# A change to a kernel

A Trainium2 kernel in raw Bass. Each change is traced through the code before it is run; then its result is given, and at the end why.

## The inputs

From the reference program:

~~~python
D_MODEL = 1024
BATCH = 1
SEQ = 512
DEPTH = 2
DEC_BATCH = 1
DEC_SEQ = 64
PAST_LEN = 1024
CHUNK = 64
N_A = DEPTH // 2
N_B = DEPTH - N_A
GROUP = 16
N_GROUPS = D_MODEL // GROUP
P_STATE = 64
HEAD_DIM = 64
V_DIM = 2 * HEAD_DIM
N_HEADS = D_MODEL // V_DIM
D_FF = ((8 * D_MODEL // 3 + 127) // 128) * 128
ROPE_THETA = 10000.0
Q_BLOCK = 128
ALPHA = (2 * DEPTH) ** 0.25
BETA = (8 * DEPTH) ** -0.25
LN_EPS = 1e-5
RMS_EPS = 1e-5
kernel_name = 'yoco_s5_diffattn_streaming_step'
~~~

The reference program's inputs, by name, type and shape:

~~~text
x_prompt: float32 [1, 512, 1024]
x_sample: float32 [1, 64, 1024]
cache_k: float32 [1, 1024, 8, 2, 64]
cache_v: float32 [1, 1024, 8, 128]
state_ssm_re: float32 [1, 1, 64, 64]
state_ssm_im: float32 [1, 1, 64, 64]
ln_g: float32 [2, 3, 1024]
ln_b: float32 [2, 3, 1024]
ffn_w_in: float32 [2, 2, 1024, 5632]
ffn_w_out: float32 [2, 2, 2816, 1024]
ssm_a_re: float32 [1, 64, 64]
ssm_a_im: float32 [1, 64, 64]
ssm_log_dt: float32 [1, 64]
ssm_b_re: float32 [1, 64, 64, 16]
ssm_b_im: float32 [1, 64, 64, 16]
ssm_c_re: float32 [1, 64, 16, 64]
ssm_c_im: float32 [1, 64, 16, 64]
ssm_d: float32 [1, 1024]
ssm_w_glu: float32 [1, 1024, 2048]
attn_w_q: float32 [1, 1024, 1024]
attn_w_kv: float32 [1024, 2048]
attn_lam: float32 [1, 4, 64]
attn_subln_g: float32 [1, 128]
attn_w_o: float32 [1, 1024, 1024]
~~~

## The kernel

This version passes the check below. Parts that the changes do not touch are left out, as marked.

~~~python
import math
from contextlib import ExitStack
import numpy as np
import concourse.bass as bass
from concourse import mybir
F32 = mybir.dt.float32
F32R = mybir.dt.float32r
I32 = mybir.dt.int32
ALU = mybir.AluOpType
ACT = mybir.ActivationFunctionType
AX = mybir.AxisListType
P = 128
D = 1024
DT = D // P
SEQ, DEC, PAST = 512, 64, 1024
T = SEQ + DEC
DEPTH = 2
FF = ((8 * D // 3 + 127) // 128) * 128
FT = FF // P
CHUNK = 64
HD, NH = 64, 8
GROUPS, GC, PS = 64, 16, 64
NPAIR = GROUPS // 2
ALPHA = (2 * DEPTH) ** 0.25
LN_EPS = RMS_EPS = 1e-5
SCALE = HD ** -0.5
TT = [(i * P, min(P, T - i * P)) for i in range(5)]
CS = (slice(0, 2 * P), slice(2 * P, T))
NT = (2 * P, T - 2 * P)
# ... lines 30 to 32 left out
GB = 16
NGRP = (NT[0] // (BLK * GB), NT[1] // (BLK * GB))
NBLK = (NT[0] // BLK, NT[1] // BLK)
# ... lines 36 to 39 left out
FIRST, ROWS = {}, []
# ... lines 41 to 72 left out
X_IN, X_GELU, X_LN1, X_LN2, X_LN3, X_ATT, X_LN4 = (8 * i for i in range(7))
# ... lines 74 to 86 left out
def wait(eng, sem, value):
    if value > 0:
        eng.wait_ge(sem, value)
# ... lines 90 to 99 left out
    for _ in range(steps):
# ... lines 101 to 110 left out
def idle(steps):
    for _ in range(steps):
        yield
# ... lines 114 to 116 left out
def finish(beside):
    if beside is not None:
        for _ in beside:
            pass
def build(nc, x_prompt, x_sample, cache_k, cache_v, state_re, state_im, ln_g, ln_b, w_in, w_out,
# ... lines 122 to 125 left out
    with ctx:
        def sem(name):
            return ctx.enter_context(nc.semaphore(name))
        start = (nc.sbuf_base + 31) // 32 * 32
        room = nc.sbuf_usable_end - start - 64
        ctx.enter_context(nc.sbuf_tensor("slab", [P, room], mybir.dt.uint8))
        class Map:
            def __init__(self, at):
                self.at = at
            def __call__(self, name, shape, dt=F32):
                size = 4 * int(np.prod(shape[1:]))
                t = nc.alloc_sbuf_tensor_at(name, shape, dt, offset=self.at)
                self.at += (size + 31) // 32 * 32
                assert self.at <= start + room, (name, self.at - start, room)
                return t
        keep = Map(start)
        r = keep("r", [P, DT, T])
        x_at = keep.at
        xh = [keep(f"xh{h}", [P, DT, NT[h]], F32R) for h in range(2)]
        xl_at = keep.at
        xl = [keep(f"xl{h}", [P, DT, NT[h]], F32R) for h in range(2)]
        x_end = keep.at
# ... lines 148 to 152 left out
        ident = keep("ident", [P, P])
        vec = keep("vec", [P, P])
        small = keep("small", [P, 16])
# ... lines 156 to 161 left out
        ln_end = keep.at
        sil = keep("sil", [P, NMAX])
        hf = keep("hf", [P, NMAX])
        h_at = keep.at
# ... lines 166 to 197 left out
        xtok += [gm(f"xtok{i}", [P, D]) for i in TILES_OF[1]]
        sm = Map(s5_at)
# ... lines 200 to 207 left out
        sa = [nc.alloc_sbuf_tensor_at(f"sa{h}", [P, 4 * NT[h]], F32,
                                      offset=x_at + 4 * DT * (h * NT[0]) + 16 * NT[h]) for h in range(2)]
        sb2 = [nc.alloc_sbuf_tensor_at(f"sb{h}", [P, 4 * NT[h]], F32,
                                       offset=xl_at + 4 * DT * (h * NT[0]) + 16 * NT[h]) for h in range(2)]
# ... lines 212 to 218 stand in the diff
        vT = vm("vT", [P, NH, T])
        vm = Map(km.at - 4 * NH * T)
        ktok = [vm(f"ktok{s}", [P, D]) for s in range(2)]
# ... lines 222 to 228 stand in the diff
        ov = [cm(f"ov{s}", [DEC, P]) for s in range(2)]
        otok = Map(h_at)("otok", [P, 5, D])
# ... lines 231 to 251 stand in the diff
        ps = ctx.enter_context(nc.psum_tensor("tile_ps", [P, PSS, 512], F32))
        misc = ctx.enter_context(nc.psum_tensor("misc", [P, 4, 512], F32))
        mflat = misc[:].rearrange("p b n -> p (b n)")
        scr_w = nc.dram_tensor("scr_w", [DT, P, 2 * 4 * P], F32).ap()
# ... lines 256 to 264 left out
        xh_ready = [sem(f"xh_ready{h}") for h in range(2)]
        x_ready = [sem(f"x_ready{h}") for h in range(2)]
# ... lines 267 to 295 left out
        def link(eng, ins):
            steps[0] += 1
            ins.then_inc(step_, 1)
            eng.wait_ge(step_, steps[0])
# ... lines 300 to 316 left out
        def sp_plain(sp, key, view, count, after=None):
# ... lines 318 to 326 left out
        def act_hi(act, n):
            if n < N_TILES:
# ... lines 329 to 331 left out
                nc.scalar.copy(wh[n % WS][:, 0:k, :], raw[n % RAWS][:, 0:k, :]).then_inc(w_hi, 1)
        def dve_lo(dve, n):
            if n < N_TILES:
                k = ROWS[n]
                dve.wait_ge(w_hi, n + 1)
                nc.vector.tensor_tensor(wl[n % WS][:, 0:k, :], raw[n % RAWS][:, 0:k, :],
                                        wh[n % WS][:, 0:k, :].bitcast(F32), ALU.subtract).then_inc(w_lo, 1)
# ... lines 339 to 341 left out
        def pe_tile(pe, n, h, hi, lo, ready=None, have=0):
# ... lines 343 to 345 left out
            for kk in range(ROWS[n]):
                if ready is not None:
                    pe.wait_ge(ready, have + kk + 1)
                xa, xb = hi[:, kk, 0:NT[h]], lo[:, kk, 0:NT[h]]
                nc.tensor.matmul(o, wh[w][:, kk, :], xa, start=kk == 0, stop=False)
                nc.tensor.matmul(o, wh[w][:, kk, :], xb, start=False, stop=False)
                mm = nc.tensor.matmul(o, wl[w][:, kk, :], xa, start=False, stop=kk == ROWS[n] - 1)
            mm.then_inc(tile_done, 1)
        def bank(n, h):
            return ps[:, n % PSS, 0:NT[h]]
        def pe_plain(pe, key, h, count, have, beside=None):
            for i in range(count):
                pe_tile(pe, FIRST[key] + i, h, xh[h], xl[h], None if i else x_ready[h], have)
                step(beside)
        def pe_in(pe, f, h, p, beside=None):
# ... lines 361 to 363 left out
        def pe_out(pe, f, h, p, beside=None):
# ... lines 365 to 367 left out
        def act_in(act, f, h, p, beside=None):
            N = NT[h]
            for i in range(PARTS[p]):
# ... lines 371 to 378 left out
                nc.scalar.copy(hh[:, i, 0:N], hf[:, 0:N]).then_inc(hh_ready, 1)
                step(beside)
        def act_out(act, f, h, p, beside=None):
            act_prepare(act, ("out", f, h, p), DT, beside)
        def act_prepare(act, key, count, beside):
            for i in range(count):
                act_hi(act, FIRST[key] + i + WS)
                step(beside)
        def dve_in(dve, f, h, p, beside=None):
# ... lines 388 to 399 left out
        def dve_out(dve, f, h, p, beside=None):
            dve_add(dve, ("out", f, h, p), h, 1.0 if p else ALPHA, beside)
        def dve_add(dve, key, h, alpha, beside=None):
            for d in range(DT):
                n = FIRST[key] + d
                dve.wait_ge(tile_done, n + 1)
                nc.vector.scalar_tensor_tensor(out=r[:, d, CS[h]], in0=r[:, d, CS[h]], scalar=alpha, in1=bank(n, h),
                                               op0=ALU.mult, op1=ALU.add).then_inc(drained[n % PSS], 1)
                dve_lo(dve, n + WS)
                step(beside)
# ... lines 410 to 419 left out
        def pool_in(pool, f, h, p, beside=None):
# ... lines 421 to 429 left out
        def pool_out(pool, f, h, p, beside=None):
# ... lines 431 to 458 left out
            def square(d):
                act.wait_ge(ln_cent, 8 * e + d + 1)
                if d > 2:
                    act.wait_ge(ln_zq, 7 * e + max(1, d - 3))
                nc.scalar.activation(sq[d % 3][:, 0:N], r[:, d, CS[h]], ACT.Square).then_inc(ln_sq, 1)
# ... lines 464 to 716 left out
        def v_cmul(dve, orr, oi, ar, ai, br, bi, t0, t1, by=1):
# ... lines 718 to 968 left out
        INPUTS = 4
# ... lines 970 to 1151 left out
        def pool_s5(pool, h):
            at = 0
            for grp in range(2):
                yield from idle(outputs_at(h, grp) + 11 - at)
                at = outputs_at(h, grp) + 13
# ... lines 1157 to 1163 left out
        def pe_s5(pe, h):
            n = NBLK[h]
            yield from idle(INPUTS)
            for dt in range(DT):
# ... lines 1168 to 1177 left out
                for ri in range(2):
                    for q in range(4):
                        mm = nc.tensor.matmul(misc[:, 2 * s + ri, q * n:(q + 1) * n], wt2[s][:, ri, q, :],
# ... lines 1181 to 1183 left out
            at = INPUTS + 2 * DT
            for grp in range(2):
                yield from idle(outputs_at(h, grp) - at)
                at = outputs_at(h, grp) + 4
# ... lines 1188 to 1192 left out
                for d in range(4):
                    pe.wait_ge(s_bl[d], 32 * (2 * h + grp + 1))
                    for q in range(4):
# ... lines 1196 to 1198 left out
                        for ri in range(2):
                            mm = nc.tensor.matmul(o.rearrange("p (g i) -> p g i", i=GB), cp2[d][:, ri, q, :],
# ... lines 1201 to 1205 left out
            if h:
# ... lines 1207 to 1209 left out
                for k in range(4):
                    nc.tensor.transpose(misc[0:NPAIR, 0, k * P:(k + 1) * P], hlast[:, k % 2, k // 2, :],
                                        ident[:]).then_inc(s_st, 1)
            yield
        def act_glu(act, h, beside=None):
            for d in range(DT):
# ... lines 1216 to 1218 left out
                nc.scalar.activation(sil[:, 0:NT[h]], bank(n, h), ACT.Sigmoid).then_inc(drained[n % PSS], 1)
# ... lines 1220 to 1223 left out
        def dve_glu(dve, h, beside=None):
# ... lines 1225 to 1241 left out
        def pool_glu(pool, h, beside=None):
# ... lines 1243 to 1248 left out
        s_rope = sem("heads_rotated")
# ... lines 1250 to 1254 left out
        def act_rope(act, key, h, done, beside=None):
            for j in range(NH):
                n = FIRST[key] + j
                act.wait_ge(tile_done, n + 1)
                wait(act, s_rope, done + j)
                for a, b in ((0, 32), (32, 0), (64, 96), (96, 64)):
                    nc.scalar.copy(sil[a:a + 32, 0:NT[h]], ps[b:b + 32, n % PSS, 0:NT[h]]).then_inc(s_swap, 1)
                act_hi(act, n + WS)
                step(beside)
        def dve_rope(dve, key, h, done, dst, beside=None):
            N = NT[h]
            dve.wait_ge(s_cs, 32)
            for j in range(NH):
# ... lines 1268 to 1271 left out
                nc.vector.tensor_tensor(sil[:, 0:N], sil[:, 0:N], sinT[:, CS[h]], ALU.mult).then_inc(s_rot, 1)
                dve.wait_ge(drained[n % PSS], n // PSS + 1)
                dve.wait_ge(s_rot, done + j + 1)
                nc.vector.tensor_tensor(dst[:, j, CS[h]], hf[:, 0:N], sil[:, 0:N], ALU.add).then_inc(s_rope, 1)
                dve_lo(dve, n + WS)
                dve.wait_ge(s_rope, done + j + 1)
                step(beside)
        def act_v(act, h, beside=None):
            for j in range(NH):
                n = FIRST["kv", h] + NH + j
                act.wait_ge(tile_done, n + 1)
                nc.scalar.copy(vT[:, j, CS[h]], bank(n, h)).then_inc(drained[n % PSS], 1)
                act_hi(act, n + WS)
                step(beside)
        def dve_v(dve, h, beside=None):
# ... lines 1287 to 1289 left out
        def pe_kv_rows(pe):
            for i, (t0, n) in enumerate(TT):
                wait(pe, s_kc, i)
                if i == 0:
                    pe.wait_ge(s_rope, 2 * NH)
                for j in range(NH):
                    mm = nc.tensor.transpose(mflat[0:n, j * P:(j + 1) * P], kT[:, j, t0:t0 + n], ident[:])
                mm.then_inc(s_kvt, 1)
# ... lines 1298 to 1302 left out
                for j in range(NH):
                    mm = nc.tensor.transpose(mflat[0:n, 1024 + j * P:1024 + (j + 1) * P], vT[:, j, t0:t0 + n],
                                             ident[:])
                mm.then_inc(s_kvt, 1)
                yield from idle(3)
        def act_kv_rows(act):
            for i, (t0, n) in enumerate(TT):
# ... lines 1310 to 1312 left out
                nc.scalar.copy(ktok[i % 2][0:n, :], mflat[0:n, 0:1024]).then_inc(s_kc, 1)
# ... lines 1314 to 1322 left out
        def dve_kv_rows(dve):
            nc.vector.memset(vtok[DEC:P, 4, :], 0.0)
            for i, (t0, n) in enumerate(TT):
                yield from idle(2)
                dve.wait_ge(s_kvt, 2 * i + 2)
                nc.vector.tensor_copy(vtok[0:n, i, :], mflat[0:n, 1024:2048]).then_inc(s_vc, 1)
                yield from idle(2)
        ITEMS = 4 * NH
        psb = ps[:].rearrange("p (b m) n -> p b m n", b=2)
        s_qs = sem("queries_staged")
        s_sc = sem("scores")
        s_max = sem("maxima")
        s_exp = sem("exponentials")
# ... lines 1336 to 1338 left out
        s_o = sem("pv_done")
        s_oe = sem("o_copied")
        s_zq = sem("qs_cleared")
        v_mx = sem("v_stats")
        z_qs = sem("sample_queries_staged")
        z_kt = sem("cached_k_transposed")
        z_ktc = sem("cached_k_copied")
        z_sc = sem("sample_scores")
        z_own = sem("sample_own_scores")
# ... lines 1348 to 1357 left out
        z_fin = sem("sample_heads")
        s_sq = sem("squared_outputs")
        s_nq = sem("squared_norms")
        s_ck = [sem(f"cached_k_loaded{s}") for s in range(2)]
# ... lines 1362 to 1379 stand in the diff
            for b in range(2):
# ... lines 1381 to 1386 stand in the diff
                wait(pool, s_sc, it - 1)
# ... lines 1388 to 1409 stand in the diff
            if it == 0:
                pe.wait_ge(s_kc, 5)
                pe.wait_ge(s_vc, 5)
            pe.wait_ge(s_qs, 2 * it + 2)
            if 2 <= it < 4:
                for n in range(FIRST["o", 0] - PSS + 2 * b, FIRST["o", 0] - PSS + 2 * b + 2):
                    pe.wait_ge(drained[n % PSS], n // PSS + 1)
            wait(pe, s_exp, 2 * it - 2)
            kn = (i + 1) * P
            for m in range(2):
                o = bank_pair(it)[:, m]
                nc.tensor.matmul(o[:, 0:kn], qs[b][:, m, :], head(kT, h, slice(0, kn)), start=True, stop=False)
                mm = nc.tensor.matmul(o[:, kn - CHUNK:kn], mask_q, mask_k, start=False, stop=True)
            mm.then_inc(s_sc, 1)
        def pe_attn_start(pe):
            yield from idle(4)
            for it in range(2):
                pe_scores(pe, it)
                yield
        def dve_attn_start(dve):
# ... lines 1430 to 1433 left out
            dve_combine(dve, 0)
# ... lines 1435 to 1440 left out
        def pe_attn(pe):
            def transposes(i, h, b, it):
                pe.wait_ge(s_pr, it + 1)
                wait(pe, s_ptc, it - 1)
                for kt in range(i + 1):
                    mm = nc.tensor.transpose(misc[:, b, kt * P:(kt + 1) * P], ex[b][:, 0, kt * P:(kt + 1) * P],
                                             ident[:])
                mm.then_inc(s_pt, 1)
            def output(i, h, b, it):
                pe.wait_ge(s_ptc, it + 1)
                if it < 2:
                    pe.wait_ge(s_exp, 4)
                wait(pe, s_oe, it - 1)
                for kt in range(i + 1):
# ... lines 1455 to 1473 stand in the diff
                pe.wait_ge(z_ktc, h + 1)
                wait(pe, z_ptc, 2 * (h - 1))
                for c in range(2):
                    mm = nc.tensor.matmul(psb[:, b, c, :], qd[b][:, :], kTc[b][:, c * 512:(c + 1) * 512],
# ... lines 1478 to 1490 stand in the diff
                for kt in range(PAST // P):
                    nc.tensor.transpose(psb[:, b].rearrange("p c n -> p (c n)")[:, kt * P:(kt + 1) * P],
                                        exS[b][:, kt * P:(kt + 1) * P], ident[:])
                nc.tensor.transpose(misc[0:DEC, 2 + b, P:2 * P], exS[b][:, PAST:PAST + DEC], ident[:]).then_inc(z_pt, 1)
                if h + 1 < NH:
                    scores_own(h + 1, 1 - b)
                if h + 2 < NH:
                    cached(h + 2, b)
                pe.wait_ge(z_ptc, 2 * h + 2)
                pe.wait_ge(s_cv[b], 16 * (h // 2 + 1))
                for kt in range(PAST // P):
                    nc.tensor.matmul(misc[:, 2 + b, 2 * P:3 * P], pTS[b][:, kt * P:(kt + 1) * P],
                                     cv[b][:, kt, :], start=kt == 0, stop=False, skip_group_check=True)
                nc.tensor.matmul(misc[:, 2 + b, 2 * P:3 * P], pTS[b][0:DEC, PAST:PAST + P], vhead(4, h, DEC),
# ... lines 1505 to 1525 stand in the diff
            V.tensor_scalar(st[:, 2:4], st[:, 0:2], -SCALE, None, ALU.mult).then_inc(s_max, 1)
# ... lines 1527 to 1533 stand in the diff
            dve.wait_ge(v_rc, 2 * it + 1)
            V.scalar_tensor_tensor(out=st[:, 8:9], in0=st[:, 4:5], scalar=small[:, 1:2], in1=st[:, 7:8],
                                   op0=ALU.mult, op1=ALU.mult).then_inc(v_rc, 1)
# ... lines 1537 to 1553 stand in the diff
                V.reduce_max(st[:, 0:1], psb[:, b].rearrange("p c n -> p (c n)"), axis=AX.X).then_inc(z_big, 1)
            def shift_s(h, b):
                st = stz[:, b]
                dve.wait_ge(z_own, h + 1)
                V.reduce_max(st[:, 1:2], misc[:, 2 + b, 0:DEC], axis=AX.X).then_inc(z_st, 1)
                dve.wait_ge(z_big, h + 1)
                dve.wait_ge(z_st, 2 * h + 1)
                V.tensor_tensor(st[:, 2:3], st[:, 0:1], st[:, 1:2], ALU.max).then_inc(z_st, 1)
                dve.wait_ge(z_st, 2 * h + 2)
                V.tensor_scalar(st[:, 3:4], st[:, 2:3], -SCALE, None, ALU.mult).then_inc(z_max, 1)
            def weights(h, b):
                st = stz[:, b]
                dve.wait_ge(z_exp, 2 * h + 2)
                V.tensor_tensor(st[:, 4:5], st[:, 4:5], st[:, 5:6], ALU.add).then_inc(z_sum, 1)
                dve.wait_ge(z_sum, 2 * h + 1)
                V.reciprocal(st[:, 7:8], st[:, 4:5]).then_inc(z_sum, 1)
                dve.wait_ge(z_sum, 2 * h + 2)
                V.tensor_tensor(st[:, 6:7], st[:, 7:8], small[:, 4:5], ALU.mult).then_inc(z_w, 1)
            def finish(h, b):
                dve.wait_ge(z_ov, h + 1)
# ... lines 1574 to 1621 stand in the diff
            act.wait_ge(s_max, it + 1)
# ... lines 1623 to 1641 stand in the diff
                wait(act, z_pt, h - 1)
                A.activation(exS[b][:, 0:PAST], psb[:, b].rearrange("p c n -> p (c n)"), ACT.Exp, scale=SCALE,
                             bias=st[:, 3:4], accum_out=st[:, 4:5]).then_inc(z_exp, 1)
                A.activation(exS[b][:, PAST:PAST + DEC], misc[:, 2 + b, 0:DEC], ACT.Exp, scale=SCALE,
                             bias=st[:, 3:4], accum_out=st[:, 5:6]).then_inc(z_exp, 1)
            exps_s(0, 0)
            for h in range(NH):
# ... lines 1649 to 1651 left out
                A.copy(pTS[b][:, 0:PAST], psb[:, b].rearrange("p c n -> p (c n)")).then_inc(z_ptc, 1)
                A.copy(pTS[b][0:DEC, PAST:PAST + P], misc[0:DEC, 2 + b, P:2 * P]).then_inc(z_ptc, 1)
                if h + 1 < NH:
                    exps_s(h + 1, 1 - b)
                act.wait_ge(z_o, h + 1)
                act.wait_ge(z_w, h + 1)
# ... lines 1658 to 1686 stand in the diff
                if h < NH:
                    wait(sp, z_kt, h - 1)
                    sp.dma_start(ck[h % 2][:], cache_k[0].rearrange("(a p) h m d -> p a h (m d)", p=P)[:, :, h]
                                 ).then_inc(s_ck[h % 2], 16)
# ... lines 1691 to 1699 left out
        def y_psum(i):
            n = TT[i][1]
            pair = {2: ps[0:n, 0:2], 3: ps[0:n, 2:4]}.get(i, misc[0:n, 2:4])
            return pair.rearrange("p c n -> p (c n)")
        def pe_y_rows(pe, i, d):
            t0, n = TT[i]
            return nc.tensor.transpose(y_psum(i)[:, d * P:(d + 1) * P], r[:, d, t0:t0 + n], ident[:])
        def pe_y_a(pe):
            for i in TILES_OF[0]:
                wait(pe, s_yca, i)
                for d in range(DT):
                    pe.wait_ge(ln_out, 8 * 10 + d + 1)
                    mm = pe_y_rows(pe, i, d)
                mm.then_inc(s_yt, 1)
                yield from idle(4)
        def act_y_a(act):
            for i in TILES_OF[0]:
                yield
                act.wait_ge(s_yt, i + 1)
                nc.scalar.copy(ytok[i][:, :], y_psum(i)).then_inc(s_yca, 1)
                yield
                act.wait_ge(s_yca, i + 1)
                act.dma_start(y_prompt[0, TT[i][0]:TT[i][0] + P], ytok[i][:, :]).then_inc(s_yo, 16)
                yield from idle(2)
        def pe_y_b(pe):
# ... lines 1725 to 1727 left out
            for d in range(DT):
                pe.wait_ge(ln_out, 8 * 11 + d + 1)
                for i in TILES_OF[1]:
                    mm = pe_y_rows(pe, i, d)
                    if d == DT - 1:
                        mm.then_inc(s_yt, 1)
        def act_y_b(act):
            for k, i in enumerate((2, 4)):
                act.wait_ge(s_yt, i + 1)
                n = TT[i][1]
                nc.scalar.copy(ytok[i][0:n, :], y_psum(i)).then_inc(s_yca, 1)
# ... lines 1739 to 1744 left out
        def sp_y_b(sp):
            sp.wait_ge(s_ycd, 1)
            sp.dma_start(y_prompt[0, TT[3][0]:TT[3][0] + P], ytok[3][:, :]).then_inc(s_yo, 16)
# ... lines 1748 to 1750 left out
        def _(sp):
# ... lines 1752 to 1778 left out
        def _(act):
# ... lines 1780 to 1823 left out
            beside = act_ln(act, 3, 1, X_LN3)
            act_rope(act, ("q", 0), 0, 2 * NH, beside)
            finish(beside)
            beside = act_attn_start(act)
# ... lines 1828 to 1834 stand in the diff
            beside = act_ln(act, 4, 1, X_LN4)
            ffn(3, 0, beside)
            finish(beside)
            beside = chained(act_ln(act, 5, 0), act_y_a(act))
# ... lines 1839 to 1843 left out
        def _(dve):
# ... lines 1845 to 1872 left out
            dve_rope(dve, ("kv", 0), 0, 0, kT, beside)
            dve_v(dve, 0, beside)
            finish(beside)
            dve_rope(dve, ("kv", 1), 1, NH, kT)
# ... lines 1877 to 1885 left out
            beside = dve_ln(dve, 3, 1)
            dve_rope(dve, ("q", 0), 0, 2 * NH, qT, beside)
            finish(beside)
            beside = dve_attn_start(dve)
# ... lines 1890 to 1896 stand in the diff
            beside = dve_ln(dve, 4, 1)
            ffn(3, 0, beside)
            finish(beside)
            beside = dve_ln(dve, 5, 0)
# ... lines 1901 to 1905 left out
        def _(pool):
# ... lines 1907 to 1936 left out
            finish(pool_ln(pool, 2, 1, X_LN2))
            ffn(2, 0)
            beside = pool_ln(pool, 3, 0, X_LN3)
            ffn(2, 1, beside)
# ... lines 1941 to 1947 stand in the diff
            finish(beside)
            beside = pool_ln(pool, 4, 1, X_LN4)
            ffn(3, 0, beside)
# ... lines 1951 to 1956 left out
        def _(pe):
# ... lines 1958 to 1975 left out
            pe_plain(pe, ("glu", 1), 1, 2 * DT, X_GELU)
# ... lines 1977 to 1983 left out
            pe_plain(pe, ("kv", 0), 0, 2 * NH, X_LN2, beside)
            finish(beside)
            pe_plain(pe, ("kv", 1), 1, 2 * NH, X_LN2)
# ... lines 1987 to 1993 left out
            pe_plain(pe, ("q", 0), 0, NH, X_LN3, beside)
            finish(beside)
            beside = pe_attn_start(pe)
# ... lines 1997 to 2003 stand in the diff
            beside = pe_ln(pe, 4, 1)
            ffn(3, 0, beside)
            finish(beside)
# ... lines 2007 to 2011 left out
def rope_tables():
    half = HD // 2
    inv = (10000.0 ** (-np.arange(half) / half)).astype(np.float32)
    pos = np.concatenate([np.arange(SEQ), PAST + np.arange(DEC)]).astype(np.float32)
# ... lines 2016 to 2022 left out
_OUTS = [(1, SEQ, D), (1, DEC, D), (1, 1, GROUPS, PS), (1, 1, GROUPS, PS), (1, SEQ, NH, 2, HD),
         (1, SEQ, NH, 2 * HD), (1, 1, GROUPS, PS), (1, 1, GROUPS, PS), (1, DEC, NH, 2, HD),
         (1, DEC, NH, 2 * HD)]
def kernel(**inputs):
# ... lines 2027 to 2033 left out
    for name in _INS + list(consts):
        a = _np.ascontiguousarray(inputs[name] if name in inputs else consts[name])
        arrays[f"in_{name}_dram"] = a
        args.append(nc.dram_tensor(f"in_{name}_dram", a.shape, _mybir.dt.from_np(a.dtype), kind="ExternalInput").ap())
    for i, shape in enumerate(_OUTS):
        args.append(nc.dram_tensor(f"out_{i}_dram", shape, F32, kind="ExternalOutput").ap())
# ... lines 2040 to 2042 left out
~~~

## The check

Each version is built for the chip and then run in the instruction-level simulator with its race detector on. The run must end, and the outputs must be finite and agree with the reference within bounds. A version can fail by a data race, a semaphore race, a deadlock, NaN or inf, wrong values, a read of memory that it has not written, or a refusal by the build. The simulator fills memory that was never written with NaN and refuses most reads of bytes that still belong to an earlier tile.

## Change 1, to the kernel above

~~~diff
--- before.py
+++ after.py
@@ -212,7 +212,9 @@
         km = Map(free_at)
         cosT = km("cosT", [P, T])
         sinT = km("sinT", [P, T])
+        kt_at = km.at
         kT = km("kT", [P, NH, T])
+        vt_at = km.at
         vtok = km("vtok", [P, 5, D])
         qT = km("qT", [P, NH, T])
         vm = Map(km.at)
@@ -222,7 +224,8 @@
         cm = Map(km.at)
         ck = [cm(f"ck{s}", [P, PAST // P, P]) for s in range(2)]
         cv = [cm(f"cv{s}", [P, PAST // P, P]) for s in range(2)]
-        sts = cm("sts", [P, 2, 16])
+        sts = cm("sts", [P, 4, 12])
+        qd = [cm(f"qd{s}", [P, P]) for s in range(2)]
         ssq = cm("ssq", [P, 5 * NH])
         nrm = cm("nrm", [P, 2, 5 * NH])
         stz = cm("stz", [P, 2, 8])
@@ -231,21 +234,20 @@
         xa = Map(x_at)
         ex = [xa(f"ex{s}", [P, 2, SEQ]) for s in range(2)]
         xa = Map(xl_at)
-        qd = [xa(f"qd{s}", [P, P]) for s in range(2)]
-        pts_at = xa.at
         pT = [xa(f"pT{s}", [P, SEQ]) for s in range(2)]
         qs = [xa(f"qs{s}", [P, 2, P]) for s in range(2)]
-        assert xa.at <= xl_at + 4 * DT * NT[0]
-        exS, kTc = [], []
-        for s in range(2):
-            xb = Map((x_at, xl_at)[s] + 4 * DT * NT[0])
-            exS.append(xb(f"exS{s}", [P, PAST + DEC]))
-            kTc.append(xb(f"kTc{s}", [P, PAST]))
-            assert xb.at <= (xl_at, x_end)[s]
-        pTS = [Map((x_at, pts_at)[s])(f"pTS{s}", [P, (PAST // P + 1) * P]) for s in range(2)]
+        xa = Map(kt_at)
+        exS = [xa(f"exS{s}", [P, PAST + DEC]) for s in range(2)]
+        kTc = [xa(f"kTc{s}", [P, PAST]) for s in range(2)]
+        assert xa.at <= vt_at
+        sqs = Map(kt_at)("sqs", [DEC, D])
+        xa = Map(vt_at)
+        pTS = [xa(f"pTS{s}", [P, (PAST // P + 1) * P]) for s in range(2)]
+        assert xa.at <= vt_at + 4 * 4 * D
+        kTs = Map(ln_end)("kTs", [P, NH, DEC])
+        assert ln_end + 4 * NH * DEC <= h_at
         otx = Map(ln_at)
-        obuf = [otx(f"obuf{s}", [P, T]) for s in range(2)]
-        sqb = otx("sqb", [P, D])
+        sqb = [otx(f"sqb{s}", [P, D]) for s in range(2)]
         assert otx.at <= ln_end
         ym = Map(free_at)
         ytok = [ym(f"ytok{i}", [P, D]) for i in range(5)]
@@ -1362,18 +1364,32 @@
         s_cv = [sem(f"cached_v_loaded{s}") for s in range(2)]
         s_on = sem("heads_normalised")
         s_ns = sem("norm_roots")
-        s_ox = sem("o_scaled")
+        s_nr = sem("norm_scales")
         s_ot = sem("o_transposed")
+        s_oh = sem("second_half_of_o_high")
+        s_ol = sem("second_half_of_o_low")
+        s_kts = sem("sample_keys_copied")
+        v_rc = sem("v_reciprocals")
         ITEM = [(i, h) for pair in ((3, 0), (2, 1)) for h in range(NH) for i in pair]
+        SQUARED = (3, 0, 1, 2)
         def item(it):
             i, h = ITEM[it]
             return i, h, it % 2, it
+        OUT_AT = (3, 4, 5, 6)
+        def cached_bank(h):
+            return psb[:, h].rearrange("p c n -> p (c n)") if h < 2 else mflat[:, 0:PAST]
         def bank_pair(it):
             return misc[:, 2 * it:2 * it + 2] if it < 2 else psb[:, it % 2]
         def head(t, h, cols):
             return t[:, h, cols]
         def vhead(i, h, rows_=P):
             return vtok[0:rows_, i, h * P:(h + 1) * P]
+        s_pn = sem("heads_normalised_by_pool")
+        def normalise(eng, i):
+            n = TT[i][1]
+            o3 = otok[0:n, i].rearrange("p (h e) -> p h e", h=NH)
+            eng.tensor_tensor(o3, o3, nrm[0:n, 1, i * NH:(i + 1) * NH].unsqueeze(2).broadcast_to([n, NH, P]),
+                              ALU.mult).then_inc(s_pn if i < 2 else s_on, 1)
         def pool_attn(pool):
             G = nc.gpsimd
             pool.wait_ge(tile_done, FIRST["q", 1])
@@ -1381,6 +1397,19 @@
                 G.memset(qs[b][:].rearrange("p a b -> p (a b)"), 0.0).then_inc(s_zq, 1)
                 G.memset(qd[b][:, :], 0.0).then_inc(s_zq, 1)
             pool.wait_ge(s_zq, 4)
+            def square(n, evicted):
+                pool.wait_ge(s_oe, evicted)
+                wait(pool, s_nq, n - 1)
+                o = otok[:, SQUARED[n], :]
+                G.tensor_tensor(sqb[n % 2][:, :], o, o, ALU.mult).then_inc(s_sq, 1)
+                pool.wait_ge(s_sq, n + 1)
+            def stage(h):
+                b = h % 2
+                wait(pool, z_own, h - 1)
+                for m in range(2):
+                    G.tensor_copy(qd[b][64 * m:64 * m + 64, 64 * m:64 * m + 64],
+                                  qT[64 * m:64 * m + 64, h, SEQ:T]).then_inc(z_qs, 1)
+                pool.wait_ge(z_qs, 2 * h + 2)
             for it in range(ITEMS):
                 i, h, b, _ = item(it)
                 pool.wait_ge(s_rope, (3 if i >= 2 else 2) * NH + h + 1)
@@ -1388,22 +1417,19 @@
                 for m in range(2):
                     G.tensor_copy(qs[b][64 * m:64 * m + 64, m, :],
                                   head(qT, h, slice(i * P, i * P + P))[64 * m:64 * m + 64]).then_inc(s_qs, 1)
+                if it in (22, 26):
+                    pool.wait_ge(s_qs, 2 * it + 2)
+                    square((it - 22) // 4, ITEMS // 2)
             pool.wait_ge(s_rope, 4 * NH)
-            def square(i, n):
-                if i == 0:
-                    pool.wait_ge(s_oe, ITEMS)
-                wait(pool, s_nq, i)
-                G.tensor_tensor(sqb[0:n, :], otok[0:n, i, :], otok[0:n, i, :], ALU.mult).then_inc(s_sq, 1)
             for h in range(NH):
-                b = h % 2
-                wait(pool, z_own, h - 1)
-                for m in range(2):
-                    G.tensor_copy(qd[b][64 * m:64 * m + 64, 64 * m:64 * m + 64],
-                                  qT[64 * m:64 * m + 64, h, SEQ:T]).then_inc(z_qs, 1)
-                if 2 <= h < 6:
-                    pool.wait_ge(z_qs, 2 * h + 2)
-                    square(h - 2, P)
-                    pool.wait_ge(s_sq, h - 1)
+                stage(h)
+                if 1 <= h < 3:
+                    square(h + 1, ITEMS)
+                if h == 4:
+                    pool.wait_ge(s_nr, 1)
+                    for i in range(2):
+                        normalise(G, i)
+                    pool.wait_ge(s_pn, 2)
         def pe_scores(pe, it):
             i, h, b, _ = item(it)
             mask_q, mask_k = maskrow[0:1, 0:P], maskrow[0:1, P:P + CHUNK]
@@ -1455,19 +1481,16 @@
                     mm = nc.tensor.matmul(misc[:, 2 + b, 0:P], pT[b][:, kt * P:(kt + 1) * P], vhead(kt, h),
                                           start=kt == 0, stop=kt == i)
                 mm.then_inc(s_o, 1)
-            for it in range(ITEMS):
-                transposes(*item(it))
-                if it + 2 < ITEMS:
-                    pe_scores(pe, it + 2)
-                output(*item(it))
             def cached(h, b):
                 pe.wait_ge(s_ck[b], 16 * (h // 2 + 1))
-                if h == 0:
+                if h < 2:
+                    pe.wait_ge(s_exp, 2 * ITEMS - 2 + 2 * h)
+                if h == 2:
                     pe.wait_ge(s_ptc, ITEMS)
-                    pe.wait_ge(s_oe, ITEMS)
-                wait(pe, z_ktc, h)
+                wait(pe, z_ktc, h if h >= 2 else 0)
+                wait(pe, s_ol, 2 * (h - 5))
                 for kt in range(PAST // P):
-                    mm = nc.tensor.transpose(mflat[:, kt * P:(kt + 1) * P], ck[b][:, kt, :], ident[:])
+                    mm = nc.tensor.transpose(cached_bank(h)[:, kt * P:(kt + 1) * P], ck[b][:, kt, :], ident[:])
                 mm.then_inc(z_kt, 1)
             def scores_s(h, b):
                 pe.wait_ge(z_qs, 2 * h + 2)
@@ -1478,13 +1501,30 @@
                                           start=True, stop=True)
                 mm.then_inc(z_sc, 1)
             def scores_own(h, b):
+                if h == 0:
+                    pe.wait_ge(s_kts, 1)
+                if h < 2:
+                    pe.wait_ge(s_oe, ITEMS - 1 + h)
                 wait(pe, z_fin, h - 1)
-                nc.tensor.matmul(misc[:, 2 + b, 0:DEC], qd[b][:, :], kT[:, h, SEQ:T], start=True, stop=True,
+                nc.tensor.matmul(misc[:, 2 + b, 0:DEC], qd[b][:, :], kTs[:, h, :], start=True, stop=True,
                                  skip_group_check=True).then_inc(z_own, 1)
-            for h in range(2):
-                cached(h, h)
-                scores_s(h, h)
+            pe_scores(pe, 2)
+            transposes(*item(0))
+            transposes(*item(1))
+            output(*item(0))
+            pe_scores(pe, 3)
+            pe_scores(pe, 4)
+            for it in range(2, ITEMS):
+                transposes(*item(it))
+                output(*item(it - 1))
+                if it + 3 < ITEMS:
+                    pe_scores(pe, it + 3)
+                elif it + 3 < ITEMS + 2:
+                    cached(it + 3 - ITEMS, it + 3 - ITEMS)
+            scores_s(0, 0)
+            output(*item(ITEMS - 1))
             scores_own(0, 0)
+            scores_s(1, 1)
             for h in range(NH):
                 b = h % 2
                 pe.wait_ge(z_exp, 2 * h + 2)
@@ -1505,21 +1545,20 @@
                                  start=False, stop=True, skip_group_check=True).then_inc(z_o, 1)
                 if h + 2 < NH:
                     scores_s(h + 2, b)
-            for h in range(NH):
-                if h == 0:
-                    pe.wait_ge(s_on, 4)
-                if h >= 2:
-                    pe.wait_ge(s_ox, h - 1)
-                for i, (t0, n) in enumerate(TT):
-                    if h == 0 and i == 4:
-                        pe.wait_ge(s_on, 5)
-                    mm = nc.tensor.transpose(mflat[:, (h % 2) * 1024 + t0:(h % 2) * 1024 + t0 + n],
-                                             otok[0:n, i, h * P:(h + 1) * P], ident[0:n, 0:n])
-                mm.then_inc(s_ot, 1)
+                if h in OUT_AT:
+                    pair = OUT_AT.index(h)
+                    pe.wait_ge(s_on, 2)
+                    pe.wait_ge(s_pn, 2)
+                    wait(pe, s_ol, 2 * pair)
+                    for q in range(2):
+                        for i in range(4):
+                            mm = nc.tensor.transpose(misc[:, q, i * P:(i + 1) * P],
+                                                     otok[:, i, (2 * pair + q) * P:(2 * pair + q + 1) * P], ident[:])
+                    mm.then_inc(s_ot, 1)
         def dve_maxima(dve, it):
             V = nc.vector
             i, _, b, _ = item(it)
-            st = sts[:, b]
+            st = sts[:, it % 4]
             dve.wait_ge(s_sc, it + 1)
             V.reduce_max(st[:, 0:2], bank_pair(it)[:, :, 0:(i + 1) * P], axis=AX.X).then_inc(v_mx, 1)
             dve.wait_ge(v_mx, it + 1)
@@ -1527,7 +1566,7 @@
         def dve_combine(dve, it):
             V = nc.vector
             i, _, b, _ = item(it)
-            st = sts[:, b]
+            st = sts[:, it % 4]
             kn = (i + 1) * P
             dve.wait_ge(s_exp, 2 * it + 2)
             V.reciprocal(st[:, 6:8], st[:, 4:6]).then_inc(v_rc, 1)
@@ -1537,17 +1576,19 @@
             dve.wait_ge(v_rc, 2 * it + 2)
             V.scalar_tensor_tensor(out=ex[b][:, 0, 0:kn], in0=ex[b][:, 1, 0:kn], scalar=st[:, 8:9],
                                    in1=ex[b][:, 0, 0:kn], op0=ALU.mult, op1=ALU.add).then_inc(s_pr, 1)
+        def dve_squares(dve, n):
+            dve.wait_ge(s_sq, n + 1)
+            i = SQUARED[n]
+            nc.vector.reduce_sum(ssq[:, i * NH:(i + 1) * NH], sqb[n % 2][:, :].rearrange("p (h e) -> p h e", h=NH),
+                                 axis=AX.X).then_inc(s_nq, 1)
         def dve_attn(dve):
             V = nc.vector
-            for it in range(ITEMS):
-                if it + 1 < ITEMS:
-                    dve_combine(dve, it + 1)
-                if it + 2 < ITEMS:
-                    dve_maxima(dve, it + 2)
             def keys(h, b):
                 dve.wait_ge(z_kt, h + 1)
                 wait(dve, z_sc, h - 1)
-                V.tensor_copy(kTc[b][:, :], mflat[:, 0:PAST]).then_inc(z_ktc, 1)
+                if h == 0:
+                    dve.wait_ge(s_kts, 1)
+                V.tensor_copy(kTc[b][:, :], cached_bank(h)).then_inc(z_ktc, 1)
             def maxima_s(h, b):
                 st = stz[:, b]
                 dve.wait_ge(z_sc, h + 1)
@@ -1574,48 +1615,82 @@
                 V.scalar_tensor_tensor(out=otok[0:DEC, 4, h * P:(h + 1) * P], in0=misc[0:DEC, 2 + b, 2 * P:3 * P],
                                        scalar=stz[0:DEC, b, 6:7], in1=ov[b][:, :],
                                        op0=ALU.mult, op1=ALU.add).then_inc(z_fin, 1)
-            def squares(i, n):
-                if i < 4:
-                    dve.wait_ge(s_sq, i + 1)
+            def low(head_):
+                dve.wait_ge(xh_ready[0], X_ATT + head_ + 1)
+                dve.wait_ge(s_oh, head_ + 1)
+                for k in range(2):
+                    V.scalar_tensor_tensor(out=xl[k][:, head_, 0:2 * P], in0=misc[:, head_ % 2, 2 * P * k:2 * P * (k + 1)],
+                                           scalar=small[:, 3:4], in1=xh[k][:, head_, 0:2 * P].bitcast(F32), op0=ALU.mult,
+                                           op1=ALU.subtract).then_inc(s_ol if k else x_ready[0], 1)
+            for it in range(ITEMS):
+                if it + 1 < ITEMS:
+                    dve_combine(dve, it + 1)
+                if it + 2 < ITEMS:
+                    dve_maxima(dve, it + 2)
                 else:
-                    dve.wait_ge(z_fin, NH)
-                    link(dve, V.tensor_tensor(sqb[0:n, :], otok[0:n, i, :], otok[0:n, i, :], ALU.mult))
-                V.reduce_sum(ssq[0:n, i * NH:(i + 1) * NH], sqb[0:n, :].rearrange("p (h e) -> p h e", h=NH),
-                             axis=AX.X).then_inc(s_nq, 1)
-            def normalise(i):
-                n = TT[i][1]
-                o3 = otok[0:n, i].rearrange("p (h e) -> p h e", h=NH)
-                V.tensor_tensor(o3, o3, nrm[0:n, 1, i * NH:(i + 1) * NH].unsqueeze(2).broadcast_to([n, NH, P]),
-                                ALU.mult).then_inc(s_on, 1)
-            for h in range(2):
-                keys(h, h)
-                maxima_s(h, h)
+                    keys(it + 2 - ITEMS, it + 2 - ITEMS)
+                if it in (23, 27):
+                    dve_squares(dve, (it - 23) // 4)
+            maxima_s(0, 0)
             shift_s(0, 0)
+            maxima_s(1, 1)
             for h in range(NH):
                 b = h % 2
                 if h + 1 < NH:
                     shift_s(h + 1, 1 - b)
                 weights(h, b)
-                if h == NH - 1:
-                    normalise(3)
                 if h + 2 < NH:
                     keys(h + 2, b)
                 finish(h, b)
                 if h + 2 < NH:
                     maxima_s(h + 2, b)
-                if 1 <= h < 5:
-                    squares(h - 1, P)
-                if h == NH - 2:
+                if h < 2:
+                    dve_squares(dve, 2 + h)
+                if h == 2:
                     dve.wait_ge(s_ns, 1)
-                    link(dve, V.reciprocal(nrm[:, 1, 0:32], nrm[:, 0, 0:32]))
-                    normalise(0)
-                    normalise(1)
-                    normalise(2)
-            squares(4, DEC)
+                    V.reciprocal(nrm[:, 1, 0:32], nrm[:, 0, 0:32]).then_inc(s_nr, 1)
+                    dve.wait_ge(s_nr, 1)
+                    normalise(V, 2)
+                    normalise(V, 3)
+                if h in OUT_AT:
+                    for q in range(2):
+                        low(2 * OUT_AT.index(h) + q)
+        def dve_attn_end(dve):
+            V = nc.vector
+            dve.wait_ge(z_fin, NH)
+            link(dve, V.tensor_tensor(sqs[:, :], otok[0:DEC, 4, :], otok[0:DEC, 4, :], ALU.mult))
+            yield
+            V.reduce_sum(ssq[0:DEC, 4 * NH:5 * NH], sqs[:, :].rearrange("p (h e) -> p h e", h=NH),
+                         axis=AX.X).then_inc(s_nq, 1)
+            yield from idle(2)
             dve.wait_ge(s_ns, 2)
             link(dve, V.reciprocal(nrm[0:DEC, 1, 32:40], nrm[0:DEC, 0, 32:40]))
-            normalise(4)
-        v_rc = sem("v_reciprocals")
+            normalise(V, 4)
+            yield from idle(3)
+            dve.wait_ge(xh_ready[1], X_ATT + 8)
+            V.scalar_tensor_tensor(out=xl[1][:, :, 2 * P:NT[1]], in0=misc[:, 0, :].rearrange("p (h n) -> p h n", h=NH),
+                                   scalar=small[:, 3:4], in1=xh[1][:, :, 2 * P:NT[1]].bitcast(F32), op0=ALU.mult,
+                                   op1=ALU.subtract).then_inc(x_ready[1], 8)
+            yield
+        def act_attn_end(act):
+            yield from idle(2)
+            act.wait_ge(s_nq, 5)
+            nc.scalar.activation(nrm[0:DEC, 0, 32:40], ssq[0:DEC, 32:40], ACT.Sqrt, scale=1.0 / P,
+                                 bias=small[0:DEC, 0:1]).then_inc(s_ns, 1)
+            yield from idle(4)
+            act.wait_ge(s_ot, len(OUT_AT) + 1)
+            nc.scalar.activation(xh[1][:, :, 2 * P:NT[1]], misc[:, 0, :].rearrange("p (h n) -> p h n", h=NH), ACT.Copy,
+                                 scale=small[:, 3:4]).then_inc(xh_ready[1], 8)
+            yield
+        def pe_attn_end(pe):
+            yield from idle(5)
+            pe.wait_ge(s_on, 3)
+            pe.wait_ge(s_ol, NH)
+            for h in range(NH):
+                mm = nc.tensor.transpose(misc[:, 0, h * DEC:(h + 1) * DEC], otok[0:DEC, 4, h * P:(h + 1) * P],
+                                         ident[0:DEC, 0:DEC])
+            mm.then_inc(s_ot, 1)
+            yield
         def act_exps(act, it):
             i, _, b, _ = item(it)
             kn = (i + 1) * P
@@ -1623,19 +1698,27 @@
             wait(act, s_pt, it - 1)
             for m in range(2):
                 nc.scalar.activation(ex[b][:, m, 0:kn], bank_pair(it)[:, m, 0:kn], ACT.Exp, scale=SCALE,
-                                     bias=sts[:, b, 2 + m:3 + m], accum_out=sts[:, b, 4 + m:5 + m]).then_inc(s_exp, 1)
+                                     bias=sts[:, it % 4, 2 + m:3 + m], accum_out=sts[:, it % 4, 4 + m:5 + m]).then_inc(s_exp, 1)
         def act_attn(act):
             A = nc.scalar
+            def evict(it):
+                i, h, b, _ = item(it)
+                act.wait_ge(s_o, it + 1)
+                A.activation(otok[:, i, h * P:(h + 1) * P], misc[:, 2 + b, 0:P], ACT.Copy,
+                             scale=sts[:, it % 4, 6:7]).then_inc(s_oe, 1)
             for it in range(ITEMS):
                 i, h, b, _ = item(it)
                 act.wait_ge(s_pt, it + 1)
                 wait(act, s_o, it - 1)
                 A.copy(pT[b][:, 0:(i + 1) * P], misc[:, b, 0:(i + 1) * P]).then_inc(s_ptc, 1)
-                act.wait_ge(s_o, it + 1)
-                A.activation(otok[:, i, h * P:(h + 1) * P], misc[:, 2 + b, 0:P], ACT.Copy,
-                             scale=sts[:, b, 6:7]).then_inc(s_oe, 1)
+                if it:
+                    evict(it - 1)
                 if it + 2 < ITEMS:
                     act_exps(act, it + 2)
+                if it == 8:
+                    act.wait_ge(s_rope, 4 * NH)
+                    A.copy(kTs[:, :, :], kT[:, :, SEQ:T]).then_inc(s_kts, 1)
+            evict(ITEMS - 1)
             def exps_s(h, b):
                 st = stz[:, b]
                 act.wait_ge(z_max, h + 1)
@@ -1658,29 +1741,17 @@
                 wait(act, z_fin, h - 1)
                 A.activation(ov[b][:, :], misc[DEC:P, 2 + b, 2 * P:3 * P], ACT.Copy,
                              scale=stz[DEC:P, b, 6:7]).then_inc(z_ov, 1)
-                if h == NH - 2:
+                if h == 2:
                     act.wait_ge(s_nq, 4)
                     A.activation(nrm[:, 0, 0:32], ssq[:, 0:32], ACT.Sqrt, scale=1.0 / P,
                                  bias=small[:, 0:1]).then_inc(s_ns, 1)
-            act.wait_ge(s_nq, 5)
-            A.activation(nrm[0:DEC, 0, 32:40], ssq[0:DEC, 32:40], ACT.Sqrt, scale=1.0 / P,
-                         bias=small[0:DEC, 0:1]).then_inc(s_ns, 1)
-            for h in range(NH):
-                buf = obuf[h % 2]
-                act.wait_ge(s_ot, h + 1)
-                if h >= 2:
-                    act.wait_ge(x_ready[1], X_ATT + h - 1)
-                A.activation(buf[:, :], mflat[:, (h % 2) * 1024:(h % 2) * 1024 + T], ACT.Copy,
-                             scale=small[:, 3:4]).then_inc(s_ox, 1)
-                act.wait_ge(s_ox, h + 1)
-                for k in range(2):
-                    A.copy(xh[k][:, h, :], buf[:, CS[k]]).then_inc(xh_ready[k], 1)
-        def pool_attn_out(pool):
-            for h in range(NH):
-                for k in range(2):
-                    pool.wait_ge(xh_ready[k], X_ATT + h + 1)
-                    nc.gpsimd.tensor_tensor(xl[k][:, h, :], obuf[h % 2][:, CS[k]], xh[k][:, h, :].bitcast(F32),
-                                            ALU.subtract).then_inc(x_ready[k], 1)
+                if h in OUT_AT:
+                    pair = OUT_AT.index(h)
+                    act.wait_ge(s_ot, pair + 1)
+                    for q in range(2):
+                        for k in range(2):
+                            A.activation(xh[k][:, 2 * pair + q, 0:2 * P], misc[:, q, 2 * P * k:2 * P * (k + 1)], ACT.Copy,
+                                         scale=small[:, 3:4]).then_inc(s_oh if k else xh_ready[0], 1)
         def sp_attn(sp):
             sp.wait_ge(tile_done, FIRST["q", 1])
             for h in range(NH + 1):
@@ -1828,7 +1899,9 @@
             act_rope(act, ("q", 1), 1, 3 * NH, beside)
             finish(beside)
             act_attn(act)
-            act_prepare(act, ("o", 0), DT, None)
+            beside = act_attn_end(act)
+            act_prepare(act, ("o", 0), DT, beside)
+            finish(beside)
             beside = act_ln(act, 4, 0, X_LN4)
             act_prepare(act, ("o", 1), DT, beside)
             finish(beside)
@@ -1890,7 +1963,9 @@
             dve_rope(dve, ("q", 1), 1, 3 * NH, qT, beside)
             finish(beside)
             dve_attn(dve)
-            dve_add(dve, ("o", 0), 0, ALPHA)
+            beside = dve_attn_end(dve)
+            dve_add(dve, ("o", 0), 0, ALPHA, beside)
+            finish(beside)
             beside = dve_ln(dve, 4, 0)
             dve_add(dve, ("o", 1), 1, ALPHA, beside)
             finish(beside)
@@ -1941,7 +2016,6 @@
             finish(beside)
             finish(pool_ln(pool, 3, 1, X_LN3))
             pool_attn(pool)
-            pool_attn_out(pool)
             o_sums(0)
             beside = pool_ln(pool, 4, 0, X_LN4)
             o_sums(1, beside)
@@ -1997,7 +2071,9 @@
             pe_plain(pe, ("q", 1), 1, NH, X_LN3, beside)
             finish(beside)
             pe_attn(pe)
-            pe_plain(pe, ("o", 0), 0, DT, X_ATT)
+            beside = pe_attn_end(pe)
+            pe_plain(pe, ("o", 0), 0, DT, X_ATT, beside)
+            finish(beside)
             beside = pe_ln(pe, 4, 0)
             pe_plain(pe, ("o", 1), 1, DT, X_ATT, beside)
             finish(beside)
~~~

### Trace

1. The diff, in order.
 - Maps: `kt_at`, `vt_at`; `sts` becomes [P,4,12]; `qd` moves behind `cv`; `exS`/`kTc` go on `kT`, `sqs` on `exS[0]`, `pTS` on `vtok`, `kTs` on `sil`/`hf`; two `sqb`, no `obuf`.
 - Semaphores: `s_nr`, `s_oh`, `s_ol`, `s_kts`, `s_pn` new, `s_ox` gone, `v_rc` moved.
 - Pool: squares at items 22 and 26 and heads 1 and 2, normalises tiles 0 and 1 at head 4.
 - PE: `output` lags `transposes` by one item; `cached(0)`, `cached(1)` use `psb`; output transposes follow heads 3 to 6.
 - DVE: four `sts` slots, early `keys`, `low`. ACT: late `evict`, `kTs` copy, direct `xh` writes.
 - `*_attn_end` generators run beside the `o,0` tiles; `pool_attn_out` is removed.

2. Sizes. `kT` has 8*576*4 = 18432 bytes; `exS` 2*4352 plus `kTc` 2*4096 is 16896. `pTS` is 2*4608 = 9216, under 16384, so `vtok` tile 4 survives. `kTs` is 2048, within `sil` plus `hf` (two rows of 320 floats, 2560 bytes). `sqb` is 8192, less than the old 8704. The `cm` map grows by 1088 bytes. Columns of `sts` reach 8, under 12.

3. Start of the PE pipeline. Does any step write a bank still being read? `pe_scores(2)` writes `psb[0]`. `transposes(0)` and `transposes(1)` write misc 0 and 1 after `s_pr`, hence after exps(0), which read misc 0:2. `output(0)` writes misc 2, where item 1's scores stood, and waits `s_exp` 4. `pe_scores(4)` waits `s_exp` 6, so exps(2) has left `psb[0]`. exps(2) needs `s_pt` 1 and `s_max` 3, both from earlier PE work. No cycle.

4. Middle trip, it=16. `transposes(16)` waits `s_pr` 17 and `s_ptc` 15, so misc 0 has been copied for item 14. `output(15)` waits `s_ptc` 16 and `s_oe` 14, so misc 3 is evicted for item 13. `pe_scores(19)` waits `s_exp` 36, i.e. exps(17), which ACT issues in its trip 15 after `evict(14)`; `output(14)` stood in PE trip 15. The waits point backwards. ACT's `copy` to `pT[0]` in trip 16 waits `s_o` 15, the end of `output(14)`.

5. `sts` slots: does `evict(it)` read column 6 after reuse? The next writer is `dve_combine(it+4)`, which waits for exps(it+4), issued in ACT trip it+2; `evict(it)` is in trip it+1. The Trainium skill gives ACT a strict FIFO. Maxima(it+4) waits `s_sc` it+5, whose scores waited for exps(it+2), so the bias columns are free too.

6. Tail. PE it=29 calls `cached(0)` with `s_exp` 62 (exps(30), the last in `psb[0]`), it=30 `cached(1)` with 64. DVE does `combine(31)` then `keys(0)` at it=30, `keys(1)` at 31. `keys(0)` overwrites `kT`: its `z_kt` 1 comes from PE after the scores of item 31, and matmuls complete in program order; `s_kts` 1 covers ACT's read of `kT`. `scores_s(0)` waits `z_ktc` 1. `scores_own(0)` waits `s_oe` 31 for misc 2, `scores_own(1)` 32 for misc 3. `evict(30)` needs `s_o` 31 from PE trip 31, already issued. This closes.

7. `kTs` is written by ACT after `s_rope` 32, the last rotation, so `sil` and `hf` have been read; PE waits `s_kts`. `exS[0]` is written after `z_max` 1, which follows `keys`. `pTS` is written after the exponential transposes, which stand behind `output(31)` on PE, so PE's reads of `vtok` tiles 0 to 3, where `pTS` lies, are over. Does a DMA of the V rows out of `vtok` still run then? Its lines and waits are left out; nothing printed decides it, and the write comes a whole attention phase later.

8. `qd` now lies on the tail of `vT`. Its memset waits `tile_done` at `FIRST["q", 1]`, the same gate under which SP loads `ck` over `vT`. The transposes of `vT` stand before the q tiles on PE, and so precede the q rotation. Closed by that order.

9. Squares. The first 16 items are tiles 3 and 0, so `s_oe` 16 suits `SQUARED` 3, 0. Square 2 waits `s_nq` 1 and square 3 waits 2, freeing `sqb[0]` and `sqb[1]`. DVE consumes at it=23, 27 and heads 0, 1; ACT takes `s_nq` 4 at head 2; DVE waits `s_ns` 1 at the end of head 2. Pool's `stage(4)` comes before its wait on `s_nr`, so PE's `scores_s(4)` at the end of head 2 is not blocked. `stage(5)` waits only for work already possible. Each normalise follows the squares that read its tile, through `s_sq`, `s_nq`, `s_ns`, `s_nr`.

10. Misc 0 and 1 are shared by `cached(h>=2)` and the output pairs. At h=3, `scores_s(5)` waits `z_ktc` 6 before pair 0 is transposed. At h=4, `cached(6)` waits `s_ol` 2, pair 0 fully read. `cached(7)` waits 4, and pair 3 at h=6 waits 6. `low(0)` waits `xh_ready[0]` 41 and `s_oh` 1, so ACT has left bank 0 and is on bank 1: no two engines share a bank. DVE's `low` at h=3 needs `s_ot` 1, PE's last act of h=3; only then does PE need `s_ol`. No cycle.

11. `xh`/`xl` half 0 overlies `ex`, `pT` and `qs`. All their readers ended with item 31, before head 3. Half 1 is no longer used by `exS`, `kTc`. Each misc row holds tiles 0 to 3; columns 0:256 go to half 0 and 256:512 to half 1's first 256, which matches `CS`. The in0 of `low` is PSUM and in1 SBUF, legal on DVE.

12. Ending generators. DVE squares at step 1, sums at step 2 (`s_nq` 5); ACT's root is at step 3 (`s_ns` 2); DVE normalises at step 4 (`s_on` 3); PE transposes after tile index 5; ACT copies at step 7, DVE subtracts at step 7. ACT's step 3 needs DVE's step 2, which needs only `act_hi` for i=0 and 1. ACT's `act_hi` for i=6 may need tile 6, which PE issues after its transposes. DVE step 7 waits `xh_ready[1]` 48, from ACT. No cycle. `sqs` overwrites `exS[0]` after `z_fin` 8, beyond its last reader. Eight transposes of 64 columns fill misc 0 exactly, after `s_ol` 8.

13. Counts. `x_ready[0]` gets eight single increments; `x_ready[1]` gets one of 8, reaching 48 as `X_LN4` expects. Is 8 legal on a compute instruction? The Trainium skill's overview says compute semaphores step by 1, against 16 for DMA. Whether the builder enforces that is not printed. This remains a residual risk. PE waits 41 to 48, all met at once only after the sample columns are written; the earlier columns precede them on DVE and under `s_ol` 8.

14. Does LN 4's first half reuse misc while DVE reads bank 0? DVE's step 7 read is issued before `dve_add` of tile 7, on which the sums over all eight tiles depend. PE's LN lines are left out, but that dependence orders it.

15. No printed line yields a fault. The riskiest new access is `keys(0)` writing over `kT`, closed by `dve.wait_ge(z_kt, h + 1)` and `dve.wait_ge(s_kts, 1)`. Residual doubts are the V-row DMA against `pTS` and the increments of 8. The forecast is a pass.

Verdict before the run: it passes the check (chance of passing: 77 in 100).

### Result

The version passed the check. It also gave the right result on a Trainium2 chip.

## Why change 1 passed

A near version failed with a data race:

~~~text
PsumBankConflict: PSUM bank conflict (core 0): DVE READ(misc) and the earlier Activation READ(misc) both use PSUM bank 4, partitions 0-31, and nothing orders them: the earlier instruction is Activation instruction #1506 and engine DVE is only synchronized with Activation instructions through #1505.
Prior Instruction I-5057 : ACT Activation out=[dt.float32r@xh1_51_set:[[2560, 128], [1, 256]]] in=[dt.float32@misc_set+256:[[2048, 128], [1, 256]], 0, dt.float32@small_68_set+3:[[16, 128], [1, 1]], 0] func=ActivationFunctionType.Copy  update:S[second_half_of_o_high]++1
[cut]
~~~

From that version to this one:

~~~diff
--- before.py
+++ after.py
@@ -241,4 +241,5 @@
         kTc = [xa(f"kTc{s}", [P, PAST]) for s in range(2)]
         assert xa.at <= vt_at
+        sqs = Map(kt_at)("sqs", [DEC, D])
         xa = Map(vt_at)
         pTS = [xa(f"pTS{s}", [P, (PAST // P + 1) * P]) for s in range(2)]
@@ -1616,9 +1617,7 @@
                                        op0=ALU.mult, op1=ALU.add).then_inc(z_fin, 1)
             def low(head_):
+                dve.wait_ge(xh_ready[0], X_ATT + head_ + 1)
+                dve.wait_ge(s_oh, head_ + 1)
                 for k in range(2):
-                    if k == 0:
-                        dve.wait_ge(xh_ready[0], X_ATT + head_ + 1)
-                    else:
-                        dve.wait_ge(s_oh, head_ + 1)
                     V.scalar_tensor_tensor(out=xl[k][:, head_, 0:2 * P], in0=misc[:, head_ % 2, 2 * P * k:2 * P * (k + 1)],
                                            scalar=small[:, 3:4], in1=xh[k][:, head_, 0:2 * P].bitcast(F32), op0=ALU.mult,
@@ -1660,7 +1659,7 @@
             V = nc.vector
             dve.wait_ge(z_fin, NH)
-            link(dve, V.tensor_tensor(sqb[0][0:DEC, :], otok[0:DEC, 4, :], otok[0:DEC, 4, :], ALU.mult))
-            yield
-            V.reduce_sum(ssq[0:DEC, 4 * NH:5 * NH], sqb[0][0:DEC, :].rearrange("p (h e) -> p h e", h=NH),
+            link(dve, V.tensor_tensor(sqs[:, :], otok[0:DEC, 4, :], otok[0:DEC, 4, :], ALU.mult))
+            yield
+            V.reduce_sum(ssq[0:DEC, 4 * NH:5 * NH], sqs[:, :].rearrange("p (h e) -> p h e", h=NH),
                          axis=AX.X).then_inc(s_nq, 1)
             yield from idle(2)
~~~

The most fragile place is the handover of `misc[:, q]` from Activation to DVE. Activation reads each output bank twice: columns 0:256 for `xh[0]`, then 256:512 for `xh[1]`. DVE's `low` reads the same bank.

The deciding rule is in the PSUM skill page and in the message: two engines may not use one bank and quadrant at once, two reads included, even at disjoint columns.

The near version let the k=0 read start after `xh_ready[0]` alone. Its message names Activation #1506, reading `misc_set+256` and incrementing `second_half_of_o_high`, with DVE synchronized only through #1505. That fits the k=1 copy of head 0 against DVE's k=0 read; the DVE instruction id is cut, so that side is likely.

The passing version issues both `dve.wait_ge(xh_ready[0], X_ATT + head_ + 1)` and `dve.wait_ge(s_oh, head_ + 1)` before the loop. For head 0 these are 41 and 1, so both Activation reads of bank q are over and its next ones are in the other bank. PE does not rewrite the pair before `s_ol` reaches 2 per finished pair. The other edit, `sqs` for `sqb[0]`, does not bear on this message.

The trace in hindsight. The forecast was right. Step 10 decided it: `low(0)` waits 41 and 1, "so ACT has left bank 0", which is exactly what the near version lacked. Step 15 ranked `keys(0)` over `kT` as the riskiest access, while the near failure lay in `low`. Step 7 (V-row DMA against `pTS`), step 8 (the `vT` transposes before the q rotation) and step 14 (the LN lines) rested on left-out lines. The simulator pass reports no race there for this version. Step 13's doubt is settled by both runs: the builder accepts `then_inc(x_ready[1], 8)` on a compute instruction, and the chip gave the right result.

To carry over. When one engine empties a PSUM bank in several reads and another engine then reads the same bank and quadrant, check that the second waits for the last of those reads, not just for the one that produced its own operand.
